# A change to a kernel

A Trainium2 kernel in raw Bass. Each change is traced through the code before it is run; then its result is given, and at the end why.

## The inputs

From the reference program:

~~~python
D_MODEL = 1024
BATCH = 1
SEQ = 256
DEPTH = 1
CTX_LEN = 256
GRID_W = 64
EPS = 1e-6
ML_WIDTH = D_MODEL // 2
ML_HEADS = 4
ML_HEAD_DIM = ML_WIDTH // ML_HEADS
ML_CHUNK = 128
GLA_WIDTH = D_MODEL - ML_WIDTH
GLA_HEADS = 4
GLA_DV = GLA_WIDTH // GLA_HEADS
GLA_KEY_WIDTH = GLA_WIDTH // 2
GLA_DK = GLA_KEY_WIDTH // GLA_HEADS
GLA_RANK = 16
GLA_TAU = 16.0
GLA_CHUNK = 64
CONV_W = 3
MIX_WIDTH = ML_WIDTH + GLA_WIDTH
PROJ_WIDTHS = (ML_WIDTH, ML_WIDTH, ML_WIDTH, ML_WIDTH, 4 * ML_HEADS,
               GLA_KEY_WIDTH, GLA_KEY_WIDTH, GLA_WIDTH, GLA_WIDTH, 2 * GLA_RANK)
P_TOTAL = sum(PROJ_WIDTHS)
PEER_HEADS = 8
PEER_NKEYS = 128
PEER_EXPERTS = PEER_NKEYS * PEER_NKEYS
PEER_TOPK = 16
PEER_QDIM = 256
PEER_BLOCK = 128
DEPTH_2 = 2
HEAD_DIM = 64
ROPE_THETA = 10000.0
ATTN_SCALE = HEAD_DIM ** -0.5
Q_BLOCK = 128
ATT_WIDTH = D_MODEL // 2
ATT_HEADS = ATT_WIDTH // HEAD_DIM
ATT_KV_HEADS = ATT_HEADS // 4
ATT_GROUP = ATT_HEADS // ATT_KV_HEADS
NA_WIDTH = D_MODEL // 4
def setup_inputs(seed=0):
    out = dict(first_inputs(seed))
    for name, value in second_inputs(seed + 1).items():
        if name != "x":
            out[name + "_2"] = value
    return out
def setup_inputs(seed=0):
    import zlib
    import numpy as np
    out = dict(_drawn_inputs(seed))
    spreads = {}
    factors = {'norm1_g': 7.104,
     'ml_norm_g': 28.588,
     'gla_alpha_b': 6.839,
     'gla_norm_g': 8.0,
     'norm2_g': 6.04,
     'norm_f_g': 2.727,
     'ctx_2': 3.488,
     'norm_gain_2': 8.0,
     'b_mod_2': 4.913,
     'att_q_gain_2': 8.0,
     'att_k_gain_2': 8.0,
     'pool_scale_2': 8.0,
     'na_q_gain_2': 8.0,
     'na_k_gain_2': 8.0,
     'na_rpb_2': 26.56}
    for name, (base, spread) in spreads.items():
        noise = np.random.default_rng([zlib.crc32(name.encode()), seed]).standard_normal(out[name].shape)
        drawn = base * np.exp(spread * noise) if base else spread * noise
        out[name] = jnp.asarray(drawn.astype(out[name].dtype))
    for name, factor in factors.items():
        out[name] = (out[name] * factor).astype(out[name].dtype)
    return out
~~~

## The kernel

This version passes the check below. Parts that the changes do not touch are left out, as marked.

~~~python
from contextlib import ExitStack
import numpy as np
import concourse.bass as bass
from concourse import mybir
F32 = mybir.dt.float32
F32R = mybir.dt.float32r
U32 = mybir.dt.uint32
ACT = mybir.ActivationFunctionType
ALU = mybir.AluOpType
AX = mybir.AxisListType.X
P = 128
D = 1024
C = D // P
T = 256
NT = T // P
GRID = 64
EPS = 1e-6
WT = 2048
WC = WT // C
WSLOTS = 4
HALF = WT // 2
SPLIT1 = (0, 1, 2)
U_HALF = 32 // WSLOTS
N_SPLIT1 = 2 * len(SPLIT1) * U_HALF
N_SPLIT2 = N_SPLIT1 + 2 * WSLOTS * U_HALF
NB = 6
HEADS = 4
GRANK = 16
GC = 64
NGC = T // GC
PH, PK, TOPK = 8, 128, 16
NEG = -1e30
BIG = -3e38
MQ, MK, MV, MO, MG = 0, 512, 1024, 1536, 2048
GQ, GK, GV, GR, GLR = 2064, 2320, 2576, 3088, 3600
IN_TILES = ([(None, 48)] + [(MQ + i * WC, WC) for i in range(2)] + [(MK + i * WC, WC) for i in range(2)]
            + [(MV + i * WC, WC) for i in range(2)] + [(MO + i * WC, WC) for i in range(2)]
            + [(GQ, WC), (GK, WC)] + [(GV + i * WC, WC) for i in range(2)] + [(GR + i * WC, WC) for i in range(2)])
N_MOD1, N_IN, N_OUT, N_WQ = 6 * D // WC, len(IN_TILES), D // WC, 2048 // WC
N_MOD2 = 3 * D // WC
MOD_UNITS = (N_MOD1 + 2 * N_MOD2) // 2
MOD_FIRST = 4
MOD_LATER = {"gr": 1, "mlstm": 2, "alpha": 1, "kdn": 2, "state": 1, "att": 1}
N_PRE = N_MOD1 + 2 * N_MOD2 + N_IN + N_OUT + N_WQ + 1
N_PEER = 64
IN2 = 2816
N_IN2 = IN2 // WC
N_TILES = N_PRE + 2 * N_PEER + 2 * (N_IN2 + N_OUT)
AQ, AK, AV, AG, BZ, BG, NQ, NK, NV, NG = 0, 512, 640, 768, 1280, 1536, 1792, 2048, 2304, 2560
WINDOWS = (2, 4, 8, 16)
N_CONST, N_CONST2 = 7, 7
def gla_chunk(n, d):
    if n < NGC:
        return NGC + n if d == 0 else 2 * NGC - 1 - n
    return n - NGC if d == 0 else 2 * NGC - 1 - n
def attn_list(layer):
    return [(layer, src, kind, tt, h) for src in ((0, 1) if layer == 0 else (0,))
            for kind, heads in (("a", 8), ("n", 4)) for tt in range(NT) for h in range(heads)]
ATTN_ALL = attn_list(0) + attn_list(1)
ATTN_GROUPS = list(dict.fromkeys(a[:4] for a in ATTN_ALL))
def attn_index(a):
    return ATTN_ALL.index(a)
def attn_group(*g):
    return ATTN_GROUPS.index(g)
def qk_pairs(layer, src):
    ps = [("aqT", h, AQ + 64 * h) for h in range(0, 8, 2)] + [("akT", 0, AK)]
    ps += [("nqT", h, NQ + 64 * h) for h in (0, 2)] + [("nkT", h, NK + 64 * h) for h in (0, 2)]
    if layer == 1 and src == 1:
        ps = [q for q in ps if q[0] in ("akT", "nkT")]
    return ps
def norm_groups(layer, src):
    gs = [(AQ, 8, "aq"), (AK, 2, "ak"), (NQ, 4, "nq"), (NK, 4, "nk")]
    if layer == 1 and src == 1:
        gs = [g for g in gs if g[2] in ("ak", "nk")]
    return gs
def n_norms(layer, src):
    return NT * sum(g[1] for g in norm_groups(layer, src))
def z_tiles(layer, src):
    return (2, 8, 9) if layer == 1 and src == 1 else tuple(range(N_IN2))
class Layout:
    def __init__(self):
        self.at, self.n = {}, 0
    def add(self, name, n):
        self.at[name] = (self.n, n)
        self.n += n
    def __getitem__(self, name):
        o, n = self.at[name]
        return slice(o, o + n)
# ... lines 89 to 101 left out
    for layer in range(2):
# ... lines 103 to 106 left out
def constants():
    a, b, c, _, _, _ = layouts()
    A = np.zeros((P, a.n), np.float32)
# ... lines 110 to 112 left out
    B = np.zeros((P, b.n), np.float32)
# ... lines 114 to 125 left out
    for tt in range(NT):
# ... lines 127 to 145 left out
def build(nc, W, CA, CB, CC, POOL, VEC, ROW1, NORMF, ROW2, LRW2, POOLW, X, CTX, CTX2, RPB, OUT):
    la, lb, lc, lv, lr1, lr2 = layouts()
    with ExitStack() as ctx:
        def sb(name, shape):
            return ctx.enter_context(nc.sbuf_tensor(name, shape, F32))
        sems = {}
        def S(name):
            if name not in sems:
                sems[name] = ctx.enter_context(nc.semaphore(name))
            return sems[name]
# ... lines 156 to 160 left out
        ring = sb("ring", [P, WSLOTS, WT])
# ... lines 162 to 168 left out
        AR = 39000
        arena_at = nc.sbuf_base
        arena = sb("arena", [P, AR])
        banks = [ctx.enter_context(nc.psum_tensor(f"bank{i}", [P, 512], F32)) for i in range(8)]
# ... lines 173 to 176 left out
        cursor = [0]
        def shaped(ap, shape):
            if len(shape) == 2:
                return ap.rearrange("p (a b) -> p a b", a=shape[0])
            if len(shape) == 3:
                return ap.rearrange("p (a b c) -> p a b c", a=shape[0], b=shape[1])
            if len(shape) == 4:
                return ap.rearrange("p (a b c d) -> p a b c d", a=shape[0], b=shape[1], c=shape[2])
            return ap
        def region(off, *shape):
            n = int(np.prod(shape))
            assert off + n <= AR, (off, n)
            return shaped(arena[:, off:off + n], shape)
        def bump(*shape):
            r = region(cursor[0], *shape)
            cursor[0] += int(np.prod(shape))
            return r
# ... lines 194 to 206 left out
        EW, PW = region(base, 2, 4, T), region(base + 2048, 2, 4, T)
# ... lines 208 to 221 left out
        cursor[0] = base
# ... lines 223 to 236 left out
        cursor[0] = base
# ... lines 238 to 244 left out
        GH = region(0, P, T)
        cursor[0] = 64 * T
# ... lines 247 to 259 left out
        cursor[0] = P * T
        peT = h2T
        def parts(name, at, *shape):
            return nc.alloc_sbuf_tensor_at(name, [P] + list(shape), F32R, offset=at)
        w_rest = parts("w_rest", ring_at, WSLOTS, WT)
# ... lines 265 to 268 left out
        g_high = parts("g_high", arena_at + 4 * cursor[0], 2, 2, T)
        g_rest = parts("g_rest", arena_at + 4 * cursor[0] + 4096, 2, 2, T)
        oh = bump(2, 2, 4, P)
        h2_rest = parts("h2_rest", arena_at + 4 * cursor[0], C, T)
        selT = bump(3, T)
        cursor[0] += C * T - 3 * T
        assert cursor[0] <= AR
        cursor[0] = 0
        hT2, mixT3 = region(0, C, 2 * T), region(0, 2, C, T)
        aqT = bump(8, T)
        akT = bump(2, 2 * T)
        nqT = bump(4, T)
        nkT = bump(4, 2 * T)
        c2 = bump(NT, D)
        z = bump(4, IN2)
        xn3 = bump(4, D)
        mix3 = xn3
        rt = bump(2, 640)
        ytmp2 = shaped(rt[:, 0, 0:512], (NT, WC))
        pw = bump(2, 512)
        pt = bump(2, 4, P)
        diag2 = region(cursor[0] - 2048, C, P)
        plT = bump(4, T)
        braw = bump(NT, HEADS, T)
        bm = bump(NT, HEADS, T)
        poolc = bump(NT, 4, T)
        row2 = bump(lr2.n)
        normf = bump(D)
        plw = bump(2, 4, 64)
        cC = bump(lc.n)
        g2b = bump(2, D)
        units, order, emptied_n = {}, [], {"dve": 0, "act": 0}
        tiles_n, before_peer = [0], {}
        def stored(eng, key):
            u = units[key]
            eng.wait_ge(S("emptied_" + u["by"]), u["idx"] + 1)
        def take(eng, key):
            u = units[key]
            eng.wait_ge(S(u["sem"]), u["val"])
            return banks[u["bank"]]
        freed = {"dve": 0, "act": 0}
        def free(ins, key):
            u = units[key]
            assert freed[u["by"]] == u["idx"], (key, freed, u)
            freed[u["by"]] += 1
            ins.then_inc(S("emptied_" + u["by"]), 1)
        def w3(w):
            return w.rearrange("p (c n) -> p c n", c=C)
        block = ctx.enter_context(nc.Block())
        @block.tensor
        def _(pe):
            opened = [None]
            def qk_transpose(layer, src, n, col):
                bank = open_unit(("qk", layer, src, n), "act" if n % 2 else "dve")
                for k in range(2):
                    for tt in range(NT):
                        last = pe.transpose(bank[0:64, k * T + tt * P:k * T + tt * P + P],
                                            z[:, 2 * src + tt, col + 64 * k:col + 64 * k + 64], ident)
                close_unit(last)
            def open_unit(key, by):
                n = len(order)
                if n >= NB:
                    stored(pe, order[n - NB])
                assert opened[0] is None
                opened[0] = key
                units[key] = dict(bank=n % NB, by=by, idx=emptied_n[by])
                emptied_n[by] += 1
                order.append(key)
                return banks[n % NB]
            filled = [0]
            def close_unit(ins, weights=False):
                u = units[opened[0]]
                opened[0] = None
                if weights:
                    u["sem"], u["val"] = "tile_used", tiles_n[0]
                    ins.then_inc(S("tile_used"), 1)
                else:
                    filled[0] += 1
                    u["sem"], u["val"] = "unit_filled", filled[0]
                    ins.then_inc(S("unit_filled"), 1)
            def weights():
                n = tiles_n[0]
                tiles_n[0] += 1
                pe.wait_ge(S(f"tile_landed{n % WSLOTS}"), 16 * (n // WSLOTS + 1))
                return ring[:, n % WSLOTS, :]
            def mm(out, lhsT, rhs, c=0, n=1):
                return pe.matmul(out, lhsT=lhsT, rhs=rhs, start=(c == 0), stop=(c == n - 1))
            mod_at = [0]
            def modulation(n=1):
                for _ in range(n):
# ... lines 359 to 364 left out
                    for k in range(2):
# ... lines 366 to 368 left out
                        if k == 0:
                            last.then_inc(S("tile_used"), 1)
                    close_unit(last, weights=True)
                    if u not in (0, MOD_FIRST):
# ... lines 373 to 375 left out
            def mod_columns(u):
                stored(pe, ("modrow", u))
                for k in range(4):
                    o = (4 * u + k) * 2
                    last = pe.transpose(banks[7][:, o:o + 2], modrow[0:2, u % 2, k * P:(k + 1) * P], ident[0:2, 0:2])
                last.then_inc(S("mod_columns"), 1)
            def transposed(key, src_tiles, by):
                for cc in range(4):
                    bank = open_unit(key + (cc,), by)
                    for k in range(2):
                        for tt in range(NT):
                            last = pe.transpose(bank[:, k * T + tt * P:k * T + tt * P + P],
                                                src_tiles[tt][:, (2 * cc + k) * P:(2 * cc + k + 1) * P], ident)
                    close_unit(last)
            def rows_of(key, hsrc, cols, w, by, weights=False):
                bank = open_unit(key, by)
                for tt in range(NT):
                    for c in range(C):
                        last = mm(bank[:, tt * WC:(tt + 1) * WC], hsrc[:, c, cols + tt * P:cols + tt * P + P],
                                  w[:, c, :], c, C)
                close_unit(last, weights)
# ... lines 397 to 573 left out
            pe.wait_ge(S("emptied_act"), emptied_n["act"])
            def three(out, highs, rests, wh, wr, idx, first):
                pe.wait_ge(S("w_high_ready"), idx)
                for c in range(C):
# ... lines 578 to 586 left out
                return last
            def experts(first, split, split_before):
                with pe.Fori(0, U_HALF) as it:
                    for k in range(WSLOTS):
                        landed = pe.snap(it * 16 + 16 * ((N_PRE + first) // WSLOTS + 1))
                        free_n = pe.snap(it * WSLOTS + first + k + 1)
                        idx = [pe.snap(it * (2 * len(split)) + split_before + 2 * split.index(k) + a + 1)
                               for a in range(2)] if k in split else None
                        pe.wait_ge(S(f"tile_landed{k}"), landed)
                        pe.wait_ge(S("u_bank_free"), free_n)
                        w = ring[:, k, :].rearrange("p (a c n) -> p a c n", a=2, c=C)
                        wr = w_rest[:, k, :].rearrange("p (a c n) -> p a c n", a=2, c=C)
                        for a in range(2):
# ... lines 600 to 604 left out
                            else:
                                for c in range(C):
                                    last = mm(out, w[:, a, c, :], h2T[:, c, :], c, C)
                        last.then_inc(S("tile_used"), 1)
            pe.wait_ge(S("h2_rest_ready"), 1)
            experts(0, SPLIT1, 0)
# ... lines 611 to 630 left out
            with pe.Fori(0, N_PEER // WSLOTS) as it:
                for k in range(WSLOTS):
# ... lines 633 to 636 left out
                    for a in range(2):
                        last = three(lambda c: banks[c // 2][:, (c % 2) * T:(c % 2 + 1) * T],
                                     lambda c: g_high[:, k % 2, a, :], lambda c: g_rest[:, k % 2, a, :],
                                     w_high[:, a, :].rearrange("p (c n) -> p c n", c=C), wr[:, a], idx[a], False)
                    last.then_inc(S("tile_used"), 1)
            tiles_n[0] = N_PRE + 2 * N_PEER
            pe.wait_ge(S("peT_ready"), 1)
            for tt in range(NT):
                for half in range(2):
                    bank = open_unit(("pe", tt, half), "dve")
                    for k in range(4):
                        last = pe.transpose(bank[:, k * P:(k + 1) * P], peT[:, 4 * half + k, tt * P:(tt + 1) * P],
                                            ident)
                    close_unit(last)
            pe.wait_ge(S("const2_loaded"), 16 * N_CONST2)
            n_xn, n_attn, n_gap = 6, 0, 0
            for layer in range(2):
                for src in range(2):
                    n_xn += 2
                    pe.wait_ge(S("xn_ready"), n_xn)
                    transposed(("hT2", layer, src), [xn3[:, 2 * src + tt, :] for tt in range(NT)], "dve")
                stored(pe, ("hT2", layer, 1, 3))
                for i in range(N_IN2):
                    w = w3(weights())
                    two = i in z_tiles(layer, 1)
                    rows_of(("z", layer, i, 0), hT2, 0, w, "act", weights=not two)
                    if two:
                        rows_of(("z", layer, i, 1), hT2, T, w, "dve", weights=True)
                for src in range(2):
                    pe.wait_ge(S("qk_ready"), 2 * layer + src + 1)
                    if src == 1:
                        continue
                    for n, (buf, h, col) in enumerate(qk_pairs(layer, src)):
                        qk_transpose(layer, src, n, col)
                for n, (buf, h, col) in enumerate(qk_pairs(layer, 1)):
                    if buf in ("akT", "nkT"):
                        qk_transpose(layer, 1, n, col)
                todo = attn_list(layer)
                for part in range(1 if layer else 2):
# ... lines 676 to 684 left out
                    def scores(a):
                        _, src, kind, tt, h = a
                        lo, n = (0, 512) if src == 0 else (T, T)
                        q, k = (aqT[0:64, h, :], akT[0:64, h // 4, :]) if kind == "a" else \
                               (nqT[0:64, h, :], nkT[0:64, h, :])
                        bank = open_unit(("s",) + a, "act")
                        biased = kind == "n" and src == 0
                        last = pe.matmul(bank[:, 0:n], lhsT=q[:, tt * P:(tt + 1) * P], rhs=k[:, lo:lo + n],
                                         start=True, stop=not biased)
                        if biased:
                            last = pe.matmul(bank[:, 0:T], lhsT=ident, rhs=bm[:, tt, h, :], start=False, stop=True)
                        close_unit(last)
                    scores(mine[0])
                    scores(mine[1])
                    for i, a in enumerate(mine):
# ... lines 700 to 710 left out
                        if h == 0 and n_gap >= 2:
                            pe.wait_ge(S("att_free"), n_gap - 1)
                        v0 = AV + (h // 4) * 64 if kind == "a" else NV + h * 64
                        for st in range(nst):
# ... lines 715 to 737 left out
                    close_unit(last)
                srcs = (0, 1) if layer == 0 else (0,)
                for src in srcs:
                    pe.wait_ge(S("diag_ready"), 2 + 2 * layer + src)
                    for half in range(2):
                        bank = open_unit(("gb", layer, src, half), "act")
                        close_unit(mm(bank[:, :], ones, diag2[:, 4 * half:4 * half + 4, :]))
                    pe.wait_ge(S("mix_ready"), 2 + 2 * layer + src)
                    transposed(("mT", layer, src), [mix3[:, 2 * src + tt, :] for tt in range(NT)], "act")
                stored(pe, ("mT", layer, srcs[-1], 3))
                for i in range(N_OUT):
                    w = w3(weights())
                    for src in srcs:
                        rows_of(("y2", layer, i, src), mixT3[:, src], 0, w, "dve", weights=(src == srcs[-1]))
            assert tiles_n[0] == N_TILES
        @block.sync
        def _(sp):
            def fetch(row, k):
                sp.dma_start(ring[:, k, :], W[row]).then_inc(S(f"tile_landed{k}"), 16)
            for k in range(WSLOTS):
                fetch(k, k)
            rounds = (N_TILES - WSLOTS) // WSLOTS
            with sp.Fori(0, rounds) as it:
                for k in range(WSLOTS):
                    row = sp.snap(it * WSLOTS + WSLOTS + k)
                    used = sp.snap(it * WSLOTS + k + 1)
                    sp.wait_ge(S("tile_used"), used)
                    fetch(row, k)
            for n in range(WSLOTS * (rounds + 1), N_TILES):
                sp.wait_ge(S("tile_used"), n - WSLOTS + 1)
                fetch(n, n % WSLOTS)
            sp.wait_ge(S("x_final"), 1)
            sp.dma_start(OUT.rearrange("b (t p) d -> p (b t) d", p=P), x[:, :, :]).then_inc(S("out_done"), 16)
            sp.wait_ge(S("out_done"), 16)
        @block.gpsimd
        def _(pool):
            nc.gpsimd.memset(vml[:, :, :, P:P + 1], 1.0).then_inc(S("vml_ones"), 1)
            pool.wait_ge(S("mlstm_done"), 1)
            nc.gpsimd.memset(qz, 0.0).then_inc(S("gla_zero"), 1)
            nc.gpsimd.memset(qs, 0.0).then_inc(S("gla_zero"), 1)
            nc.gpsimd.memset(att, 0.0).then_inc(S("gla_zero"), 1)
            nc.gpsimd.memset(Sst, 0.0).then_inc(S("gla_zero"), 1)
            with pool.Fori(0, U_HALF) as it:
                for j, k in enumerate(SPLIT1):
                    for a in range(2):
                        n = pool.snap(it * (2 * len(SPLIT1)) + 2 * j + a + 1)
                        half = slice(a * HALF, (a + 1) * HALF)
                        pool.wait_ge(S("w_high_ready"), n)
                        nc.gpsimd.tensor_tensor(w_rest[:, k, half], ring[:, k, half], w_high[:, a, :].bitcast(F32),
                                                ALU.subtract).then_inc(S("w_rest_ready"), 1)
            pool.wait_ge(S("selT_stored"), 1)
            def differences(b, col):
                nc.gpsimd.tensor_tensor(dif[:, b], iota.unsqueeze(1).to_broadcast([P, 4, P]),
                                        selT[:, 1, bass.ds(col, 4)].unsqueeze(2).to_broadcast([P, 4, P]),
                                        ALU.subtract).then_inc(S("dif_ready"), 1)
            for b in range(2):
                differences(b, 4 * b)
            with pool.Fori(0, T // 8 - 1) as it:
                for b in range(2):
                    n = pool.snap(it * 2 + b + 1)
                    col = pool.snap(it * 8 + 8 + 4 * b)
                    pool.wait_ge(S("oh2_ready"), n)
                    differences(b, col)
            pool.wait_ge(S("peT_ready"), 1)
            c2n = S("const2_loaded")
            pool.dma_start(normf, NORMF.partition_broadcast(P)).then_inc(c2n, 16)
            pool.dma_start(c2, CTX2.rearrange("b (t p) d -> p (b t) d", p=P)).then_inc(c2n, 16)
            pool.dma_start(poolc.rearrange("p a b c -> p (a b c)"), POOL).then_inc(c2n, 16)
            pool.dma_start(cC, CC).then_inc(c2n, 16)
            pool.dma_start(row2, ROW2.partition_broadcast(P)).then_inc(c2n, 16)
            for layer in range(2):
                pool.dma_start(plw[0:64, layer], POOLW[layer].rearrange("g i o -> i g o")).then_inc(c2n, 16)
            for layer in range(2):
                if layer == 1:
                    pool.wait_ge(S("bias_ready"), 1)
                for qr in range(4):
                    for h in range(HEADS):
                        off = ((layer * HEADS + h) * 15 + 7 - qr) * 31 - 48
                        dst = braw[(qr % 2) * 64:(qr % 2) * 64 + 64, qr // 2, h, :]
                        pool.dma_start(dst.rearrange("p (r c) -> p r c", r=4),
                                       bass.AP(tensor=RPB.tensor, offset=off, ap=[[1, 64], [31, 4], [1, 64]])
                                       ).then_inc(S(f"rpb_loaded{layer}"), 16)
        @block.scalar
        def _(act):
            steps = [0]
            def link(ins):
                steps[0] += 1
                ins.then_inc(S("act_step"), 1)
                act.wait_ge(S("act_step"), steps[0])
            n_rsqrt = [0]
            def rsqrt(n):
                n_rsqrt[0] += 1
                act.wait_ge(S("ms_ready"), n_rsqrt[0])
                link(nc.scalar.activation(rs[:, 2, 0:n], rs[:, 1, 0:n], ACT.Ln))
                nc.scalar.activation(rs[:, 3, 0:n], rs[:, 2, 0:n], ACT.Exp, scale=-0.5).then_inc(S("r0_ready"), 1)
            n_ss = [0]
            def square_sums(tiles, junk):
                for i, t in enumerate(tiles):
                    if n_ss[0]:
                        act.wait_ge(S("ss_ready"), n_ss[0])
                    n_ss[0] += 1
                    nc.scalar.activation(junk, t, ACT.Square, accum_out=rs[:, 0, i:i + 1]
                                         ).then_inc(S("ss_ready"), 1)
# ... lines 841 to 853 left out
            def copy_out(key, dst, src=None, scale=None):
                bank = take(act, key)
                src = bank[:, :] if src is None else src(bank)
                if scale is None:
                    free(nc.scalar.copy(dst, src), key)
                else:
                    free(nc.scalar.mul(dst, src, scale), key)
            pair = lambda b: b[:, :].rearrange("p (a n) -> p a n", a=2)
            mod_at = [0]
            def modulation(n=1):
                for _ in range(n):
                    u = mod_at[0]
                    if u == MOD_UNITS:
                        return
                    mod_at[0] += 1
                    if u >= 2:
                        act.wait_ge(S("mod_columns"), u - 1)
                    copy_out(("modrow", u), modrow[0:2, u % 2, :], lambda b: b[0:2, :])
# ... lines 872 to 907 left out
                    def weight(st, dst, src):
                        return nc.scalar.activation(EW[:, d, st, dst:dst + src.shape[1]], src, ACT.Exp,
                                                    bias=acol[:, st, d, h:h + 1])
# ... lines 911 to 947 left out
            stored(act, ("h2T", 3))
            nc.scalar.activation(h2_high[:, :, :], h2T[:, :, :], ACT.Copy).then_inc(S("h2_high_ready"), 1)
            for i in range(N_WQ):
                copy_out(("wq", i), qTp[:, 2 * i:2 * i + 2, :], pair)
# ... lines 952 to 957 left out
            def val(e):
                return e if isinstance(e, int) else act.snap(e)
            def high(k, landed, idx):
                act.wait_ge(S(f"tile_landed{k}"), landed)
                for a in range(2):
                    if not (isinstance(idx[a], int) and idx[a] < 0):
                        act.wait_ge(S("w_high_used"), idx[a])
                        act.wait_ge(S("w_rest_ready"), idx[a])
                    nc.scalar.activation(w_high[:, a, :], ring[:, k, a * HALF:(a + 1) * HALF], ACT.Copy
                                         ).then_inc(S("w_high_ready"), 1)
            def gelu(k, used, col):
                act.wait_ge(S("tile_used"), used)
                nc.scalar.activation(GH[:, bass.ds(col, 2), :], banks[k][:, :].rearrange("p (a t) -> p a t", a=2),
                                     ACT.Gelu).then_inc(S("u_bank_free"), 1)
            def expert_tiles(it, tile, split, split_before):
                for k in range(WSLOTS):
                    landed = val(it * 16 + 16 * ((N_PRE + tile) // WSLOTS + 1))
                    if k in split:
                        idx = [val(it * (2 * len(split)) + split_before + 2 * split.index(k) + a - 1)
                               for a in range(2)]
                        high(k, landed, idx)
                    if not (isinstance(it, int) and tile + k == 0):
                        gelu((k - 1) % WSLOTS, val(it * WSLOTS + N_PRE + tile + k),
                             val(it * (2 * WSLOTS) + 2 * (tile + k - 1)))
# ... lines 982 to 991 left out
            def onehots(b, n):
                act.wait_ge(S("dif_ready"), n)
                nc.scalar.activation(dif[:, b], dif[:, b], ACT.Square).then_inc(S("dif_squared"), 1)
                act.wait_ge(S("dif_squared"), n)
                nc.scalar.activation(oh[:, b, 1], dif[:, b], ACT.Relu, bias=ones[:, 0:1], scale=-1.0
                                     ).then_inc(S("oh2_ready"), 1)
# ... lines 998 to 1006 left out
            with act.Fori(0, N_PEER // WSLOTS) as it:
                for k in range(WSLOTS):
# ... lines 1009 to 1011 left out
                    idx = [act.snap(it * (2 * WSLOTS) + N_SPLIT2 + 2 * k + a - 1) for a in range(2)]
                    act.wait_ge(S("tile_used"), used)
                    nc.scalar.activation(g_high[:, k % 2], GH[:, bass.ds(col, 2), :], ACT.Copy
                                         ).then_inc(S("g_high_ready"), 1)
                    high(k, landed, idx)
            act.wait_ge(S("x_ready"), 2)
            square_sums([x[:, 0, :], x[:, 1, :]], z[:, 0, 0:D])
            rsqrt(2)
            n_attn, n_x = 0, 2
            act.wait_ge(S("const2_loaded"), 16 * N_CONST2)
            for layer in range(2):
                n_x += 1
                act.wait_ge(S("x_ready"), n_x)
                square_sums([x[:, 0, :], x[:, 1, :], c2[:, 0, :], c2[:, 1, :]], z[:, 0, 0:D])
                rsqrt(4)
                for i in range(N_IN2):
                    copy_out(("z", layer, i, 0), z[:, 0:2, i * WC:(i + 1) * WC], pair)
                for src in ((0, 1) if layer == 0 else (0,)):
                    stored(act, ("z", layer, N_IN2 - 1, src))
                    for tt in range(NT):
                        zt = 2 * src + tt
                        for o, (col, n) in zip((0, 512, 768), ((AG, 512), (BG, 256), (NG, 256))):
                            last = nc.scalar.activation(xn3[:, zt, o:o + n], z[:, zt, col:col + n], ACT.Exp, scale=-1.0)
                    last.then_inc(S("gate2_exp"), 1)
                for src in range(2):
                    rsqrt(n_norms(layer, src))
                bufs = dict(aqT=aqT, akT=akT, nqT=nqT, nkT=nkT)
                def qk_out(src, n, buf, h):
                    if n % 2:
                        lo = src * T if buf in ("akT", "nkT") else 0
                        copy_out(("qk", layer, src, n), bufs[buf][0:64, h:h + 2, lo:lo + T],
                                 lambda b: b[0:64, :].rearrange("p (a t) -> p a t", a=2))
# ... lines 1044 to 1049 left out
                for part in range(1 if layer else 2):
# ... lines 1051 to 1055 left out
                    for i, a in enumerate(mine):
                        _, src, kind, tt, h = a
                        n = 512 if src == 0 else T
                        act.wait_ge(S("negmax_ready"), n_attn + i + 1)
                        if i >= 2:
                            take(act, ("t",) + mine[i - 2])
# ... lines 1062 to 1067 left out
                                                  bias=tiny[:, 1, u % 16:u % 16 + 1],
                                                  accum_out=tiny[:, 2 + g % 2, h:h + 1]), ("s",) + a)
                    n_attn += len(mine)
                srcs = (0, 1) if layer == 0 else (0,)
                for src in srcs:
                    for half in range(2):
                        copy_out(("gb", layer, src, half), g2b[:, src, half * 512:(half + 1) * 512])
                    for cc in range(4):
                        copy_out(("mT", layer, src, cc), mixT3[:, src, 2 * cc:2 * cc + 2, :], pair)
        @block.vector
        def _(dve):
            steps = [0]
            def link(ins):
                steps[0] += 1
                ins.then_inc(S("dve_step"), 1)
                dve.wait_ge(S("dve_step"), steps[0])
            tt_, ts_, stt = nc.vector.tensor_tensor, nc.vector.tensor_scalar, nc.vector.scalar_tensor_tensor
            n_rsqrt = [0]
            def rsqrt(n, width):
                n_rsqrt[0] += 1
                ms, r, a = rs[:, 1, 0:n], rs[:, 3, 0:n], rs[:, 4, 0:n]
                ts_(ms, rs[:, 0, 0:n], 1.0 / width, EPS, ALU.mult, ALU.add).then_inc(S("ms_ready"), 1)
                dve.wait_ge(S("r0_ready"), n_rsqrt[0])
                link(tt_(a, r, r, ALU.mult))
                link(tt_(a, a, ms, ALU.mult))
                link(ts_(a, a, -0.5, 1.5, ALU.mult, ALU.add))
                link(tt_(r, r, a, ALU.mult))
            n_ss = [0]
            def norm_rows(tiles, outs):
                n_ss[0] += len(tiles)
                dve.wait_ge(S("ss_ready"), n_ss[0])
                rsqrt(len(tiles), D)
                for i, (t, o) in enumerate(zip(tiles, outs)):
                    ts_(o, t, rs[:, 3, i:i + 1], None, ALU.mult).then_inc(S("xn_ready"), 1)
            def bc(ap, shape, axis):
                return ap.unsqueeze(axis).to_broadcast(shape)
            def vcol(name, i=0):
                return vec[:, lv[name].start + i:lv[name].start + i + 1]
            def modulated(key, dst, g, sh):
                for cc in range(4):
                    bank = take(dve, key + (cc,))
                    for k in range(2):
                        c = 2 * cc + k
                        ins = ts_(dst(c), bank[:, k * T:(k + 1) * T], gain[:, g, c:c + 1], sh(c), ALU.mult, ALU.add)
                    free(ins, key + (cc,))
# ... lines 1113 to 1119 left out
            def mod_bias(dst, name, lo, n, col):
                o = lv[name].start + lo
                link(tt_(dst, banks[7][:, 2 * col:2 * (col + n)].rearrange("p (j v) -> p j v", v=2),
                         bc(vec[:, o:o + n], [P, n, 2], 2), ALU.add))
# ... lines 1124 to 1142 left out
            def conv(u, dst, feat, width, ready):
                u = u.rearrange("p (r c) -> p r c", c=width)
                y = dst.rearrange("p (r c) -> p r c", c=width)
                link(ts_(y, u, cw[:, 1, feat:feat + 1], None, ALU.mult))
                link(stt(out=y[:, :, 1:width], in0=u[:, :, 0:width - 1], scalar=cw[:, 0, feat:feat + 1],
                         in1=y[:, :, 1:width], op0=ALU.mult, op1=ALU.add))
                return stt(out=y[:, :, 0:width - 1], in0=u[:, :, 1:width], scalar=cw[:, 2, feat:feat + 1],
                           in1=y[:, :, 0:width - 1], op0=ALU.mult, op1=ALU.add)
# ... lines 1151 to 1298 left out
                    def state(n):
                        if n < NGC:
                            return Sct[:, d, n % 2]
                        return Sst[:, d, gla_chunk(n, d)]
# ... lines 1303 to 1347 left out
            def residual(key, dst, gate, i, tmp):
                bank = take(dve, key)
                cols = slice(i * WC, (i + 1) * WC)
                free(tt_(tmp, bank[:, :].rearrange("p (t n) -> p t n", t=NT), bc(gate[:, cols], [P, NT, WC], 1),
                         ALU.mult), key)
                stored(dve, key)
                link(tt_(dst[:, :, cols], dst[:, :, cols], tmp, ALU.add))
# ... lines 1355 to 1361 left out
            def top16(vals, scratch, out_v, out_i, n):
                link(nc.vector.max(out_v[:, 0:8], vals))
                nc.vector.max_index(out_i[:, 0:8].bitcast(U32), out_v[:, 0:8], vals)
                link(nc.vector.match_replace(scratch[:, 0:n], out_v[:, 0:8], vals, BIG))
                link(nc.vector.max(out_v[:, 8:16], scratch[:, 0:n]))
                link(nc.vector.max_index(out_i[:, 8:16].bitcast(U32), out_v[:, 8:16], scratch[:, 0:n]))
# ... lines 1368 to 1399 left out
            def rests(k, n):
                for a in range(2):
                    half = slice(a * HALF, (a + 1) * HALF)
                    dve.wait_ge(S("w_high_ready"), n[a])
                    tt_(w_rest[:, k, half], ring[:, k, half], w_high[:, a, :].bitcast(F32), ALU.subtract
                        ).then_inc(S("w_rest_ready"), 1)
            dve.wait_ge(S("w_rest_ready"), N_SPLIT1)
            with dve.Fori(0, U_HALF) as it:
                for k in range(WSLOTS):
                    rests(k, [dve.snap(it * (2 * WSLOTS) + N_SPLIT1 + 2 * k + a + 1) for a in range(2)])
            dve.wait_ge(S("tile_used"), N_PRE + N_PEER)
            link(nc.vector.tensor_copy(selT[:, 0:2, :].rearrange("p a t -> p (a t)"), banks[6][:, :]))
            link(nc.vector.tensor_copy(selT[:, 2, :], banks[7][:, 0:T]))
            dve.sem_inc(S("selT_stored"), 1)
            dve.wait_ge(S("u_bank_free"), WSLOTS + N_PEER)
            dve.sem_inc(S("w_bank_free"), 2)
            def weighted_onehots(b, first):
                for k in range(4):
                    one = bass.ds(first[k], 1)
                    ins = ts_(oh[:, b, 0, k, :], iota, selT[:, 0, one], selT[:, 2, one], ALU.is_equal, ALU.mult)
                ins.then_inc(S("oh_ready"), 1)
            def weigh(b, col, n):
                dve.wait_ge(S("w_filled"), n)
                g = GH[:, :, bass.ds(col, 4)]
                tt_(g, g, banks[4 + b][:, :].rearrange("p (t i) -> p i t", t=4), ALU.mult
                    ).then_inc(S("w_bank_free"), 1)
# ... lines 1426 to 1435 left out
            with dve.Fori(0, N_PEER // WSLOTS) as it:
                for k in range(WSLOTS):
# ... lines 1438 to 1443 left out
                    rests(k, idx)
            dve.wait_ge(S("tile_used"), N_PRE + 2 * N_PEER)
            for c in range(C):
                link(ts_(peT[:, c, :], banks[c // 2][:, (c % 2) * T:(c % 2 + 1) * T], mod1[:, 40 + c, 0:1], None,
# ... lines 1448 to 1455 left out
            dve.sem_inc(S("x_ready"), 1)
            dve.wait_ge(S("ss_ready"), n_ss[0] + 2)
            n_ss[0] += 2
            rsqrt(2, D)
            dve.wait_ge(S("const2_loaded"), 16 * N_CONST2)
            for tt in range(NT):
                link(stt(out=x[:, tt, :], in0=x[:, tt, :], scalar=rs[:, 3, tt:tt + 1], in1=normf, op0=ALU.mult,
                         op1=ALU.mult))
            dve.sem_inc(S("x_ready"), 1)
            for layer in range(2):
                for g in (0, 1):
                    o = lv["normg2"].start + C * layer
                    link(stt(out=gain[:, 3 + g, :], in0=mod2[:, layer, 8:16, g], scalar=1.0, in1=vec[:, o:o + C],
                             op0=ALU.add, op1=ALU.mult))
                norm_rows([x[:, 0, :], x[:, 1, :], c2[:, 0, :], c2[:, 1, :]], [xn3[:, i, :] for i in range(4)])
                for src in range(2):
                    modulated(("hT2", layer, src), lambda c: hT2[:, c, src * T:(src + 1) * T], 3 + src,
                              lambda c: mod2[:, layer, c, src:src + 1])
                for i in z_tiles(layer, 1):
                    bank = take(dve, ("z", layer, i, 1))
                    free(nc.vector.tensor_copy(z[:, 2:4, i * WC:(i + 1) * WC],
                                               bank[:, :].rearrange("p (t n) -> p t n", t=NT)), ("z", layer, i, 1))
                stored(dve, ("z", layer, z_tiles(layer, 1)[-1], 1))
                stored(dve, ("z", layer, N_IN2 - 1, 0))
                if layer == 0:
                    for l2 in range(2):
                        for nm in ("aq", "nq"):
                            g = row2[:, lr2[f"{nm}{l2}"]]
# ... lines 1484 to 1534 left out
                def qk_out(src, n, buf, h):
                    if n % 2 == 0:
                        lo = src * T if buf in ("akT", "nkT") else 0
                        key = ("qk", layer, src, n)
                        bank = take(dve, key)
                        free(nc.vector.tensor_copy(bufs[buf][0:64, h:h + 2, lo:lo + T],
                                                   bank[0:64, :].rearrange("p (a t) -> p a t", a=2)), key)
# ... lines 1542 to 1553 left out
                    def negmax(a):
                        u = attn_index(a)
                        n = 512 if a[1] == 0 else T
                        bank = take(dve, ("s",) + a)
                        i = u % 16
                        link(nc.vector.tensor_reduce(tiny[:, 0, i:i + 1], bank[:, 0:n], AX, ALU.max))
                        ts_(tiny[:, 1, i:i + 1], tiny[:, 0, i:i + 1], -1.0, None, ALU.mult
                            ).then_inc(S("negmax_ready"), 1)
# ... lines 1562 to 1593 left out
                             bc(row2[:, lr2[f"pool{layer}"]], [P, NT, 256], 1), ALU.mult), ("py", layer, src))
                    stored(dve, ("py", layer, src))
                    link(tt_(m, m, z[:, 2 * src:2 * src + 2, BG:BG + 256], ALU.mult))
                for src in srcs:
                    if src == 1:
                        stored(dve, ("gb", layer, 0, 1))
                    link(tt_(diag2, id8, bc(mod2[:, layer, 16:24, src], [P, C, P], 2), ALU.mult))
                    dve.sem_inc(S("diag_ready"), 1)
                    dve.sem_inc(S("mix_ready"), 1)
                stored(dve, ("gb", layer, srcs[-1], 1))
                for i in range(N_OUT):
                    for src in srcs:
                        residual(("y2", layer, i, src), (x, c2)[src], g2b[:, src], i, ytmp2)
                if layer == 0:
                    dve.sem_inc(S("x_ready"), 1)
                else:
                    dve.sem_inc(S("x_final"), 1)
def weight_stream(i):
    def cols(w, starts):
        out = []
        for a in starts:
            t = w[:, a:a + WC]
            out.append(t.reshape(C, P, WC).transpose(1, 0, 2).reshape(P, WT))
        return out
# ... lines 1618 to 1628 left out
    rest = []
# ... lines 1630 to 1650 left out
def kernel(**inputs):
# ... lines 1652 to 1656 left out
    arrays = dict(W=weight_stream(i), CA=a, CB=b, CC=c, POOL=pool, VEC=vec, ROW1=row1,
                  NORMF=i["norm_f_g"][None], ROW2=row2, LRW2=i["gla_lr_w2"][0], POOLW=i["pool_w_2"],
                  X=i["x"], CTX=i["ctx"], CTX2=i["ctx_2"], RPB=i["na_rpb_2"][..., ::-1])
    arrays = {k: np.ascontiguousarray(v) for k, v in arrays.items()}
    nc = bacc.Bacc("TRN2", target_bir_lowering=False, num_devices=1)
    aps = {k: nc.dram_tensor(k, v.shape, F32, kind="ExternalInput").ap() for k, v in arrays.items()}
    out = nc.dram_tensor("OUT", (1, T, D), F32, kind="ExternalOutput").ap()
# ... lines 1664 to 1667 left out
~~~

## The check

Each version is built for the chip and then run in the instruction-level simulator with its race detector on. The run must end, and the outputs must be finite and agree with the reference within bounds. A version can fail by a data race, a semaphore race, a deadlock, NaN or inf, wrong values, a read of memory that it has not written, or a refusal by the build. The simulator fills memory that was never written with NaN and refuses most reads of bytes that still belong to an earlier tile. The race detector takes semaphore waits and drains, with what follows from them, as order. Queue order serves between TensorE's matmuls and transposes, except in the row-tile case below; on another engine it does not order a compute instruction's write after an earlier compute instruction's read, whatever the distance. It also counts as data races, when nothing orders them, two engines on one PSUM bank and 32-partition quadrant, reads included; two matmuls from different row tiles of one tiling mode into one bank and quadrant; and two Pool instructions in which different Q7 cores both read or both write the same 16 partitions, the cores being counted from each operand's start partition. A wait on an engine's compute instruction covers its earlier compute instructions. Most reads of SBUF or PSUM bytes last written under another tensor's name are refused, padding included.

## Change 1, to the kernel above

~~~diff
--- before.py
+++ after.py
@@ -19,7 +19,7 @@
 WC = WT // C
 WSLOTS = 4
 HALF = WT // 2
-SPLIT1 = (0, 1, 2)
+SPLIT1 = (0, 1, 2, 3)
 U_HALF = 32 // WSLOTS
 N_SPLIT1 = 2 * len(SPLIT1) * U_HALF
 N_SPLIT2 = N_SPLIT1 + 2 * WSLOTS * U_HALF
@@ -275,12 +275,17 @@
         assert cursor[0] <= AR
         cursor[0] = 0
         hT2, mixT3 = region(0, C, 2 * T), region(0, 2, C, T)
+        in_rest = parts("in_rest", arena_at, 2 * C * T)
+        in_high = parts("in_high", arena_at + 4 * 2 * C * T, 2 * C * T)
         aqT = bump(8, T)
         akT = bump(2, 2 * T)
         nqT = bump(4, T)
+        assert cursor[0] == 2 * C * T
         nkT = bump(4, 2 * T)
+        bm = bump(NT, HEADS, T)
         c2 = bump(NT, D)
         z = bump(4, IN2)
+        w2_high = parts("w2_high", arena_at + 4 * cursor[0], 2, WT)
         xn3 = bump(4, D)
         mix3 = xn3
         rt = bump(2, 640)
@@ -290,7 +295,6 @@
         diag2 = region(cursor[0] - 2048, C, P)
         plT = bump(4, T)
         braw = bump(NT, HEADS, T)
-        bm = bump(NT, HEADS, T)
         poolc = bump(NT, 4, T)
         row2 = bump(lr2.n)
         normf = bump(D)
@@ -649,19 +653,39 @@
                                             ident)
                     close_unit(last)
             pe.wait_ge(S("const2_loaded"), 16 * N_CONST2)
-            n_xn, n_attn, n_gap = 6, 0, 0
+            n_xn, n_attn, n_gap, parts_n = 6, 0, 0, 0
+            hT_parts = [p.rearrange("p (c t) -> p c t", c=C) for p in (in_high[:, :], in_rest[:, :])]
+            mT_parts = [[p.rearrange("p (s c t) -> p s c t", s=2, c=C)[:, src] for p in (in_high[:, :], in_rest[:, :])]
+                        for src in range(2)]
+            def weights_in_parts():
+                n = tiles_n[0]
+                m = n - N_PRE - 2 * N_PEER
+                tiles_n[0] += 1
+                pe.wait_ge(S("w2_high_ready"), m + 1)
+                pe.wait_ge(S("w2_rest_ready"), m + 1)
+                return w3(w2_high[:, m % 2, :]), w3(w_rest[:, n % WSLOTS, :])
+            def rows_in_parts(key, h, cols, w, by, weights):
+                bank = open_unit(key, by)
+                for tt in range(NT):
+                    at = slice(cols + tt * P, cols + tt * P + P)
+                    for i, (hp, wp) in enumerate(((h[0], w[0]), (h[1], w[0]), (h[0], w[1]))):
+                        for c in range(C):
+                            last = pe.matmul(bank[:, tt * WC:(tt + 1) * WC], lhsT=hp[:, c, at], rhs=wp[:, c, :],
+                                             start=(i == 0 and c == 0), stop=(i == 2 and c == C - 1))
+                close_unit(last, weights)
             for layer in range(2):
                 for src in range(2):
                     n_xn += 2
                     pe.wait_ge(S("xn_ready"), n_xn)
                     transposed(("hT2", layer, src), [xn3[:, 2 * src + tt, :] for tt in range(NT)], "dve")
-                stored(pe, ("hT2", layer, 1, 3))
+                parts_n += 8
+                pe.wait_ge(S("in_rest_ready"), parts_n)
                 for i in range(N_IN2):
-                    w = w3(weights())
+                    w = weights_in_parts()
                     two = i in z_tiles(layer, 1)
-                    rows_of(("z", layer, i, 0), hT2, 0, w, "act", weights=not two)
+                    rows_in_parts(("z", layer, i, 0), hT_parts, 0, w, "act", weights=not two)
                     if two:
-                        rows_of(("z", layer, i, 1), hT2, T, w, "dve", weights=True)
+                        rows_in_parts(("z", layer, i, 1), hT_parts, T, w, "dve", weights=True)
                 for src in range(2):
                     pe.wait_ge(S("qk_ready"), 2 * layer + src + 1)
                     if src == 1:
@@ -744,11 +768,12 @@
                         close_unit(mm(bank[:, :], ones, diag2[:, 4 * half:4 * half + 4, :]))
                     pe.wait_ge(S("mix_ready"), 2 + 2 * layer + src)
                     transposed(("mT", layer, src), [mix3[:, 2 * src + tt, :] for tt in range(NT)], "act")
-                stored(pe, ("mT", layer, srcs[-1], 3))
+                parts_n += 4 * len(srcs)
+                pe.wait_ge(S("in_rest_ready"), parts_n)
                 for i in range(N_OUT):
-                    w = w3(weights())
+                    w = weights_in_parts()
                     for src in srcs:
-                        rows_of(("y2", layer, i, src), mixT3[:, src], 0, w, "dve", weights=(src == srcs[-1]))
+                        rows_in_parts(("y2", layer, i, src), mT_parts[src], 0, w, "dve", weights=(src == srcs[-1]))
             assert tiles_n[0] == N_TILES
         @block.sync
         def _(sp):
@@ -807,8 +832,15 @@
             pool.dma_start(row2, ROW2.partition_broadcast(P)).then_inc(c2n, 16)
             for layer in range(2):
                 pool.dma_start(plw[0:64, layer], POOLW[layer].rearrange("g i o -> i g o")).then_inc(c2n, 16)
+            def weight_rest(m):
+                k = (N_PRE + 2 * N_PEER + m) % WSLOTS
+                pool.wait_ge(S("w2_high_ready"), m + 1)
+                nc.gpsimd.tensor_tensor(w_rest[:, k, :], ring[:, k, :], w2_high[:, m % 2, :].bitcast(F32),
+                                        ALU.subtract).then_inc(S("w2_rest_ready"), 1)
             for layer in range(2):
                 if layer == 1:
+                    for tile in range(N_IN2):
+                        weight_rest(tile)
                     pool.wait_ge(S("bias_ready"), 1)
                 for qr in range(4):
                     for h in range(HEADS):
@@ -817,6 +849,8 @@
                         pool.dma_start(dst.rearrange("p (r c) -> p r c", r=4),
                                        bass.AP(tensor=RPB.tensor, offset=off, ap=[[1, 64], [31, 4], [1, 64]])
                                        ).then_inc(S(f"rpb_loaded{layer}"), 16)
+            for tile in range(N_IN2, 2 * (N_IN2 + N_OUT)):
+                weight_rest(tile)
         @block.scalar
         def _(act):
             steps = [0]
@@ -1018,13 +1052,31 @@
             square_sums([x[:, 0, :], x[:, 1, :]], z[:, 0, 0:D])
             rsqrt(2)
             n_attn, n_x = 0, 2
+            def in_part(src, high):
+                nc.scalar.activation(high, src, ACT.Copy).then_inc(S("in_high_ready"), 1)
+            def weight_high(m):
+                n = N_PRE + 2 * N_PEER + m
+                act.wait_ge(S(f"tile_landed{n % WSLOTS}"), 16 * (n // WSLOTS + 1))
+                act.wait_ge(S("tile_used"), n - 1)
+                nc.scalar.activation(w2_high[:, m % 2, :], ring[:, n % WSLOTS, :], ACT.Copy
+                                     ).then_inc(S("w2_high_ready"), 1)
             act.wait_ge(S("const2_loaded"), 16 * N_CONST2)
             for layer in range(2):
                 n_x += 1
                 act.wait_ge(S("x_ready"), n_x)
                 square_sums([x[:, 0, :], x[:, 1, :], c2[:, 0, :], c2[:, 1, :]], z[:, 0, 0:D])
                 rsqrt(4)
+                for src in range(2):
+                    for cc in range(4):
+                        stored(act, ("hT2", layer, src, cc))
+                        in_part(hT2[:, 2 * cc:2 * cc + 2, src * T:(src + 1) * T],
+                                in_high[:, :].rearrange("p (c t) -> p c t", c=C)[:, 2 * cc:2 * cc + 2,
+                                                                                 src * T:(src + 1) * T])
+                first = layer * (N_IN2 + N_OUT)
+                weight_high(first)
                 for i in range(N_IN2):
+                    if i + 1 < N_IN2:
+                        weight_high(first + i + 1)
                     copy_out(("z", layer, i, 0), z[:, 0:2, i * WC:(i + 1) * WC], pair)
                 for src in ((0, 1) if layer == 0 else (0,)):
                     stored(act, ("z", layer, N_IN2 - 1, src))
@@ -1074,6 +1126,11 @@
                         copy_out(("gb", layer, src, half), g2b[:, src, half * 512:(half + 1) * 512])
                     for cc in range(4):
                         copy_out(("mT", layer, src, cc), mixT3[:, src, 2 * cc:2 * cc + 2, :], pair)
+                        stored(act, ("mT", layer, src, cc))
+                        in_part(mixT3[:, src, 2 * cc:2 * cc + 2, :],
+                                in_high[:, :].rearrange("p (s c t) -> p s c t", s=2, c=C)[:, src, 2 * cc:2 * cc + 2])
+                for i in range(N_OUT):
+                    weight_high(first + N_IN2 + i)
         @block.vector
         def _(dve):
             steps = [0]
@@ -1462,6 +1519,11 @@
                 link(stt(out=x[:, tt, :], in0=x[:, tt, :], scalar=rs[:, 3, tt:tt + 1], in1=normf, op0=ALU.mult,
                          op1=ALU.mult))
             dve.sem_inc(S("x_ready"), 1)
+            in_n = [0]
+            def in_rests(whole, high, rest):
+                in_n[0] += 1
+                dve.wait_ge(S("in_high_ready"), in_n[0])
+                tt_(rest, whole, high.bitcast(F32), ALU.subtract).then_inc(S("in_rest_ready"), 1)
             for layer in range(2):
                 for g in (0, 1):
                     o = lv["normg2"].start + C * layer
@@ -1471,6 +1533,9 @@
                 for src in range(2):
                     modulated(("hT2", layer, src), lambda c: hT2[:, c, src * T:(src + 1) * T], 3 + src,
                               lambda c: mod2[:, layer, c, src:src + 1])
+                    for cc in range(4):
+                        at = (slice(None), slice(2 * cc, 2 * cc + 2), slice(src * T, (src + 1) * T))
+                        in_rests(hT2[at], *[p[:, :].rearrange("p (c t) -> p c t", c=C)[at] for p in (in_high, in_rest)])
                 for i in z_tiles(layer, 1):
                     bank = take(dve, ("z", layer, i, 1))
                     free(nc.vector.tensor_copy(z[:, 2:4, i * WC:(i + 1) * WC],
@@ -1600,6 +1665,11 @@
                     link(tt_(diag2, id8, bc(mod2[:, layer, 16:24, src], [P, C, P], 2), ALU.mult))
                     dve.sem_inc(S("diag_ready"), 1)
                     dve.sem_inc(S("mix_ready"), 1)
+                for src in srcs:
+                    for cc in range(4):
+                        in_rests(mixT3[:, src, 2 * cc:2 * cc + 2],
+                                 *[p[:, :].rearrange("p (s c t) -> p s c t", s=2, c=C)[:, src, 2 * cc:2 * cc + 2]
+                                   for p in (in_high, in_rest)])
                 stored(dve, ("gb", layer, srcs[-1], 1))
                 for i in range(N_OUT):
                     for src in srcs:
~~~

### Trace

1. The hunks in order:
 - `SPLIT1` gains slot 3.
 - `in_rest` is placed over floats 0..4096 of the arena and `in_high` over 4096..8192. `bm` moves up behind `nkT`, and `w2_high` is placed at the start of `xn3`.
 - PE gets `weights_in_parts` and `rows_in_parts`, with waits on `in_rest_ready`, `w2_high_ready` and `w2_rest_ready`.
 - Pool gets `weight_rest(m)`.
 - ScalarE gets `in_part` and `weight_high`, around the z, mT and y2 stages.
 - VectorE gets `in_rests` after `modulated` and after the diag2 loop.

2. `SPLIT1`. U_HALF = 8, so N_SPLIT1 = 2·4·8 = 64 and N_SPLIT2 = 64 + 64 = 128. Pool's index is `it * 8 + 2 * j + a + 1`, running 1, 2, …, 8, then 9 and up to 64. ScalarE's `high` index is `it * 8 + 2 * k + a - 1`, which starts at -1 and 0; the guard skips the negative one. `dve.wait_ge(S("w_rest_ready"), N_SPLIT1)` and the second half's offset both follow the constant. `w_rest` already has four slots. Parts of `experts` and the peeled calls are left out and are not guessed at.

3. Layout in floats. aqT 0..2048, akT ..3072, nqT ..4096, so `assert cursor[0] == 2 * C * T` holds (4096). nkT is 4096..6144, bm ..8192, c2 ..10240, z (4·2816 = 11264) ..21504, xn3 21504..25600, rt ..26880, pw ..27904, pt ..28928, plT ..29952, braw ..32000, and poolc starts at 32000. Before the change bm was 29952..32000 and poolc also started at 32000, so the total has not grown. The shifted buffers all lie below 32768, inside GH, whose last readers finish before `peT_ready`. Pool waits for that before its loads.

4. Does the in-place `in_rest` lose data? `in_part` reads `hT2` after `stored(act, ("hT2", layer, src, cc))` and increments `in_high_ready`. `in_rests` waits for its own count and then writes the same offsets: (c, 512) in both views for hT2, (s, c, t) in both for mixT3. The counts are 8 for hT2 and 8 for mT in layer 0, then 8 and 4 in layer 1. VectorE's `in_n` goes through 1..28 and PE waits for 8, 16, 24, 28. VectorE's read after its own write is ordered through ScalarE. PE reads these bytes under `in_rest`, the name that wrote them last. This closes by `dve.wait_ge(S("in_high_ready"), in_n[0])`.

5. Is `in_high` clobbered by nkT or bm? nkT is written from qk units, which PE fills after all z matmuls. The lines that write bm are left out, so nothing rests on them. In the mT stage ScalarE has taken transposes that PE issued after the scores, so nkT and bm are no longer being read. Layer 1's first `in_part` follows `x_ready`, which VectorE raises after the last residual.

6. Weight slots. `weight_high(m)` waits `tile_used` ≥ n-1, meaning tiles up to n-2 are used, and that frees `w2_high[:, m % 2]`. For m = 2 that is tile m = 0. Pool waits `w2_high_ready` ≥ m+1 and writes `w_rest` slot n % 4, whose former tile n-4 is used. PE waits for both parts before its matmuls, so `tile_used` for tile n also covers the ring reads by ScalarE and Pool. SP's refill is therefore safe.

7. Deadlock? ScalarE at z trip i = 0 needs only older tiles for `weight_high(1)`. At i = 1 it needs tile 0 used, whose ScalarE unit it has already emptied, while VectorE empties the other. At i = 9 it needs tile 8. Pool issues the layer 0 bias loads, then rests 0..10, then waits for `bias_ready`, then rests 11..29. N_IN2 + N_OUT = 11 + 4 = 15, doubled is 30. No cycle is visible.

8. Operands. Pool's `tensor_tensor` reads and writes SBUF only. ScalarE writes F32R as it does for `w_high`. Every part matmul takes F32R on both sides, with start on the first of 24 and stop on the last. The second tt's start clears has_written bits over the bank, but the first tt's group is already finished and its data stays.

9. `w2_high` over xn3. Slot 0 is 21504..23552, that is `xn3[:, 0]` and `xn3[:, 1]`; slot 1 is `xn3[:, 2]` and `xn3[:, 3]`. On entry, `stored(act, ("hT2", 0, 1, 3))` shows that the transposes of xn3 are over before `weight_high(0)`. That side is ordered.

10. And on leaving the z loop? Who next writes xn3? ScalarE does, with `nc.scalar.activation(xn3[:, zt, o:o + n], z[:, zt, col:col + n], ACT.Exp, scale=-1.0)`, after `stored(act, ("z", layer, N_IN2 - 1, src))`. Take layer 0, last tile i = 10: m = 10, slot 0, and `z_tiles(0, 1)` is all of 0..10, so `two` is true. PE issues `("z", 0, 10, 0)` with `weights=not two` = False, so that unit closes on `unit_filled` after its own 48 matmuls. PE then issues `("z", 0, 10, 1)`, 48 more matmuls whose `rhs` is still `w2_high[:, 0]`; only their last one raises `tile_used`.

11. ScalarE's side at that time: `copy_out(("z", 0, 10, 0), …)` waits for the first unit only. The guard `if i + 1 < N_IN2` means no `weight_high` follows at i = 10, and the last one (m = 10, at i = 9) waited only for tile 8. For src = 0 the stored wait is ScalarE's own `emptied_act` count. Then Exp writes `xn3[:, 0, 0:512]` at 21504..22016, inside slot 0. Nothing has waited for `("z", 0, 10, 1)`; the wait that would cover it comes at src = 1, after both src = 0 tiles are written.

12. Could another path order it? The bank reuse waits run from ScalarE to PE. VectorE's take of `("z", 0, 10, 1)` sends ScalarE nothing before the src = 0 writes. Pool's read of slot 0 is covered, since PE waited `w2_rest_ready` before the first unit, but PE's reads are not. In time they overlap too: a copy of 512 elements and one wait stand against 48 matmuls of 256 columns. The Trainium skill's overview states that engines run in parallel and meet only through semaphores. Before the change PE's z stage read ring slots and not xn3, so this write had nothing to collide with.

13. Layer 1: z_tiles are 2, 8, 9, so tile 10 has one unit closing on `tile_used`, which ScalarE takes. That layer is ordered. The y2 stage enters after all mT units are taken, and VectorE's next write of xn3 follows the last residual. Both are ordered.

14. Ranking. The unordered pair in layer 0, ScalarE's Exp write to `xn3[:, 0]` against PE's reads of `w2_high[:, 0]` for `("z", 0, 10, 1)`, exists on every schedule. A later matmul might also read bytes written under the arena's name, but the conflict arises at the write, beside reads already under way. The forecast is a data race on SBUF.

Verdict before the run: it fails with a data race (chance of passing: 4 in 100).

### Result

The version failed with a data race.

~~~text
RaceCondition: Single-core race (core 0)
WRITE(arena) without proper synchronization with prior op READ(w2_high_57) which is PE instruction #8817, but this WRITE is only synchronized with PE instructions through #8792.
Prior Instruction I-3592 :  PE Matmult out=[dt.float32@bank2_set+256:[[512, 128], [1, 256]]] in=[dt.float32r@w2_high_57_set:[[4096, 128], [1, 256]], dt.float32r@in_high_56_set+384:[[4096, 128], [1, 128]]] start_tensor_calc=True stop_tensor_calc=False tile_size=(128, 128) tile_position=(0, 0) 
Current Instruction I-7127 : ACT Activation wait:S[emptied_act]>=82 out=[dt.float32@arena_set+21504:[[39000, 128], [1, 512]]] in=[dt.float32@arena_set+11008:[[39000, 128], [1, 512]], 0, -1, 0] func=ActivationFunctionType.Exp 
~~~

## Trying a fix

Step 11 found this fault. WRITE(arena) is I-7127, the Exp into `xn3[:, 0, 0:512]` at 21504, with only `emptied_act` >= 82 behind it. READ(w2_high_57), I-3592, is a matmul of `("z", 0, 10, 1)`, PE #8817, past the covered #8792. ScalarE must wait for tile 10's `tile_used`.

~~~diff
--- before.py
+++ after.py
@@ -1079,4 +1079,5 @@
                         weight_high(first + i + 1)
                     copy_out(("z", layer, i, 0), z[:, 0:2, i * WC:(i + 1) * WC], pair)
+                act.wait_ge(S("tile_used"), N_PRE + 2 * N_PEER + first + N_IN2)
                 for src in ((0, 1) if layer == 0 else (0,)):
                     stored(act, ("z", layer, N_IN2 - 1, src))
~~~

The count N_PRE + 2 * N_PEER + first + 11 is reached when PE's last z matmul of the layer ends, so every read of both `w2_high` slots precedes Exp. PE needs nothing from ScalarE beyond copies already issued, so no cycle arises; the next increment needs a later `weight_high`. No space changes. The remaining risk is a second fault in left-out uses of `bm` or `xn3`, or values outside the bounds. Chance of passing: 80 in 100.

The patched version passed the check.

The pass confirms that ScalarE's wait on tile 10's `tile_used` closes the race and that it hid no second fault in this check; the patched version was not run on a chip. The patch cures the fault. It gives up the overlap of layer 0's src = 0 Exp with the second unit's matmuls. In layer 1 ScalarE has already waited for that count. No other printed place shows the slip.

## Why change 1 failed

The deciding rule is the check's own: a write needs waits that order it after the other engine's read. In the passing kernel the z matmuls read `ring`, so the same Exp met no weight reads. A chip can be harmed: the Trainium skill's architecture overview says engines run in parallel unless a semaphore joins them, so Exp values could replace weights still to be read (not run).

The trace in hindsight. The forecast was right. Steps 10 and 11 decided it. Step 10 is false in one detail: of the 48 matmuls of the second unit, 32 have `w2_high[:, 0]` as `rhs`; the other 16, the third product `(h[0], w[1])`, read `w_rest`. The conflict stands without them. Step 12's "In time they overlap too" is an estimate; the message shows missing order, not timing. Step 2 leaves parts of `experts` open and step 5 leaves the lines that write `bm` open. The patched version's pass settles, for this check, the doubts of steps 4 to 8 on the in-place rests, slot reuse, deadlock and F32R operands.

To carry over. When a new operand buffer is laid over an old one, check that the next writer of the old name is ordered after every read of the new buffer. Where several accumulation units read it, that includes the last unit's matmuls, not just those of the unit that the writer copies out itself.
